# A change to a kernel

A Trainium2 kernel in Tile for eight cores. Each change is traced through the code before it is run; then its result is given, and at the end why.

## The inputs

From the reference program:

~~~python
D_MODEL = 1024
BATCH = 1
SEQ = 256
DEPTH = 2
GRID_W = 64
CTX_LEN = 256
N_HEADS = 8
N_KV_HEADS = 2
HEAD_DIM = 64
GROUP = N_HEADS // N_KV_HEADS
WINDOW = 128
BLOCK = 128
ROPE_BASE = 10000.0
ROPE_FREQS = HEAD_DIM // 4
CONF_W = 256
CONF_K = 31
SC_W = 256
SC_K = 3
FN_W = 256
FN_GROUPS = 4
FN_GROUP_W = FN_W // FN_GROUPS
N_BRANCH = 4
Q_W = N_HEADS * HEAD_DIM
KV_W = N_KV_HEADS * HEAD_DIM
IN_SIZES = (Q_W, KV_W, KV_W, 2 * CONF_W, SC_W, SC_W, SC_W, FN_W, N_BRANCH * D_MODEL)
IN_W = Q_W + 2 * KV_W + 2 * CONF_W + 3 * SC_W + FN_W + N_BRANCH * D_MODEL
D_FF = 2816
FFN_K = 3
EPS = 1e-6
NEG_INF = -1e30
kernel_name = "hybrid_parallel_mixer_dit_block"
_drawn_inputs = setup_float32
def setup_float32(seed: int = 0) -> dict:
    key = jax.random.key(0)
    ks = jax.random.split(key, 25)
    D = D_MODEL
    def nrm(k, shape, s):
        return jax.random.normal(k, shape, jnp.float32) * s
    return {
        "x": nrm(ks[0], (BATCH, SEQ, D), 1.0),
        "c": nrm(ks[1], (BATCH, D), 1.0),
        "ctx": nrm(ks[2], (BATCH, CTX_LEN, D), 1.0),
        "c_ctx": nrm(ks[3], (D,), 1.0),
        "w_ada": nrm(ks[4], (DEPTH, D, 6 * D), 0.5 * D ** -0.5),
        "b_ada": nrm(ks[5], (DEPTH, 6 * D), 0.02),
        "g_mix": 1.0 + nrm(ks[6], (DEPTH, D), 0.02),
        "w_in": nrm(ks[7], (DEPTH, D, IN_W), D ** -0.5),
        "attn_sink": nrm(ks[8], (DEPTH, N_HEADS), 1.0),
        "conf_dw_w": nrm(ks[9], (DEPTH, CONF_K, CONF_W), CONF_K ** -0.5),
        "conf_dw_b": nrm(ks[10], (DEPTH, CONF_W), 0.02),
        "conf_ln_g": 1.0 + nrm(ks[11], (DEPTH, CONF_W), 0.02),
        "conf_ln_b": nrm(ks[12], (DEPTH, CONF_W), 0.02),
        "sc_w": nrm(ks[13], (DEPTH, SC_K, SC_W), SC_K ** -0.5),
        "w_br_attn": nrm(ks[14], (DEPTH, Q_W, D), Q_W ** -0.5),
        "w_br_conf": nrm(ks[15], (DEPTH, CONF_W, D), CONF_W ** -0.5),
        "w_br_sconv": nrm(ks[16], (DEPTH, SC_W, D), SC_W ** -0.5),
        "w_br_fourier": nrm(ks[17], (DEPTH, FN_W, D), FN_W ** -0.5),
        "w_out": nrm(ks[18], (DEPTH, D, D), D ** -0.5),
        "g_ffn": 1.0 + nrm(ks[19], (DEPTH, D), 0.02),
        "w_up": nrm(ks[20], (DEPTH, D, 2 * D_FF), D ** -0.5),
        "ffn_dw_w": nrm(ks[21], (DEPTH, FFN_K, D_FF), FFN_K ** -0.5),
        "ffn_dw_b": nrm(ks[22], (DEPTH, D_FF), 0.02),
        "w_down": nrm(ks[23], (DEPTH, D_FF, D), D_FF ** -0.5),
        "g_final": 1.0 + nrm(ks[24], (D,), 0.02),
    }
def setup_float32(seed=0):
    import zlib
    import numpy as np
    out = dict(_drawn_inputs(seed))
    spreads = {}
    factors = {'ctx': 3.307,
     'g_mix': 4.827,
     'attn_sink': 8.0,
     'conf_dw_b': 64.0,
     'conf_ln_g': 200.0,
     'conf_ln_b': 200.0,
     'g_ffn': 20.199,
     'ffn_dw_b': 29.533,
     'g_final': 23.077}
    for name, (base, spread) in spreads.items():
        noise = np.random.default_rng([zlib.crc32(name.encode()), seed]).standard_normal(out[name].shape)
        drawn = base * np.exp(spread * noise) if base else spread * noise
        out[name] = __import__('jax').numpy.asarray(drawn.astype(out[name].dtype))
    for name, factor in factors.items():
        out[name] = (out[name] * factor).astype(out[name].dtype)
    return out
def setup_inputs():
    return {k: jnp.asarray(v).astype(jnp.bfloat16) for k, v in setup_float32(0).items()}
~~~

## The kernel

This version passes the check below. Parts that the changes do not touch are left out, as marked.

~~~python
import numpy as np
import ml_dtypes
from concourse import mybir
import concourse.bass as bass
bf = mybir.dt.bfloat16
f32 = mybir.dt.float32
i32 = mybir.dt.int32
AF = mybir.ActivationFunctionType
ALU = mybir.AluOpType
AX = mybir.AxisListType
E8 = ("core_a", "core_b", "hbm")
G = [list(range(8))]
EPS = 1e-6
C, X = 0, 1
def input_shard_spec():
    return {
        "c": (None, E8),
        "c_ctx": (E8,),
        "w_ada": (None, E8, None),
        "conf_dw_w": (None, None, E8),
        "conf_dw_b": (None, E8),
        "sc_w": (None, None, E8),
# ... lines 23 to 32 left out
def const_tables():
    p = np.arange(128)
    ident = np.eye(128)
    perm = np.zeros((128, 128))
    for m in range(128):
        if m % 32 < 16:
            perm[m + 16, m] = -1.0
        else:
            perm[m - 16, m] = 1.0
    q, k = p[:, None], p[None, :]
# ... lines 43 to 54 left out
    shared = np.concatenate(
        [ident, perm, mask0, mask1, rep, np.cos(ang), np.sin(ang), ct, st], axis=1
    )
    c = np.arange(64)
    per = np.zeros((8, 128, 72))
    for r in range(8):
        per[r, :, r] = 1.0
        a = 2 * np.pi * ((c[:, None] * (32 * (r % 2) + np.arange(32))[None, :]) % 64) / 64.0
        per[r, 0:64, 8:40] = np.cos(a) / 8.0
        per[r, 0:64, 40:72] = -np.sin(a) / 8.0
    return shared.astype(ml_dtypes.bfloat16), per.astype(ml_dtypes.bfloat16)
def kernel(tc, ins, outs):
    nc = tc.nc
    V, S, PE, GP, SP = nc.vector, nc.scalar, nc.tensor, nc.gpsimd, nc.sync
    sh_np, per_np = const_tables()
    sh_dram = nc.inline_tensor(sh_np, name="shared_consts")
    per_dram = nc.inline_tensor(per_np.reshape(8 * 128, 72), name="per_core_consts")
    pid = SP.partition_id()
    from contextlib import ExitStack
    with ExitStack() as es:
        W = es.enter_context(tc.sbuf_pool(name="weights", bufs=1))
        A = es.enter_context(tc.sbuf_pool(name="acts", bufs=1))
        T2 = es.enter_context(tc.sbuf_pool(name="temps", bufs=2))
        PS = es.enter_context(tc.psum_pool(name="psmm", bufs=4))
        PQ = es.enter_context(tc.psum_pool(name="pssm", bufs=4))
        uid = [0]
        def nm(base):
            uid[0] += 1
            return f"{base}{uid[0]}"
        def wt(shape, dt=bf, base="w", tag=None):
            n = nm(base)
            return W.tile(shape, dt, name=n, tag=tag if tag is not None else n)
        BUFS = {"h": 4, "yrc": 2, "yrs": 2, "yrf": 2, "yra": 2, "gate": 4, "ex8": 5, "pd": 1,
                "sr": 3, "us": 2, "ysc": 2, "yfn": 2, "ya": 2, "vt": 3, "qT": 2, "kT": 3, "m": 2, "gd": 2,
                "xsnd": 2, "msnd": 2, "ssnd": 2, "yconf": 2, "rb": 2, "s2": 2, "rs": 3}
        def at(shape, dt=bf, base="a"):
            n = nm(base)
            if base in BUFS:
                return A.tile(shape, dt, name=n, tag=base, bufs=BUFS[base])
            return A.tile(shape, dt, name=n, tag=n)
        ONE = ("mg1", "mg2", "mg12", "cxc", "csq", "dg", "gl", "xsq")
        def tt_(shape, dt, tag):
            return T2.tile(shape, dt, name=nm(tag), tag=tag, bufs=1 if tag in ONE else 2)
        def psum():
            return PS.tile([128, 512], f32, name=nm("ps"), tag="mm")
        def psq():
            return PQ.tile([128, 512], f32, name=nm("pq"), tag="sm")
        def load(out, in_):
            return SP.dma_start(out=out, in_=in_)
        def loada(out, in_):
            return S.dma_start(out=out, in_=in_)
        ccol = wt([128, 2])
        load(ccol[:, 0:1], ins["c"].rearrange("o p -> p o"))
        loada(ccol[:, 1:2], ins["c_ctx"].rearrange("(p o) -> p o", o=1))
        xt = [at([128, 2, 1024], bf, "h") for _ in range(2)]
        xo = [at([128, 2, 128], bf, "xo") for _ in range(2)]
        src = [ins["ctx"][0], ins["x"][0]]
        cst = wt([128, 2080])
        ident = cst[:, 0:128]
        ada0 = wt([128, 2048], tag="big2")
        loada(xt[X][:], src[X].rearrange("(t p) d -> p t d", p=128))
        load(cst[:, 0:128], sh_dram[:, 0:128])
        load(ada0[:], ins["w_ada"][0][:, 0:2048])
        loada(xt[C][:], src[C].rearrange("(t p) d -> p t d", p=128))
        perm = cst[:, 128:256]
        masks = [cst[:, 256:384], cst[:, 384:512]]
        rep = cst[:, 512:544]
        cosr = cst[:, 544:800]
        sinr = cst[:, 800:1056]
        ct = cst[:, 1056:1568].rearrange("p (k t) -> p k t", k=2)
        st = cst[:, 1568:2080].rearrange("p (k t) -> p k t", k=2)
        rows_b = wt([96, 128])
        load(rows_b[:], ins["b_ada"].rearrange("l (i p) -> (l i) p", p=128))
        rows_g = wt([16, 128])
        rows_a = wt([24, 128])
        load(rows_g[:], ins["g_mix"].rearrange("l (k p) -> (l k) p", p=128))
        Win, Wgt, Wbr, Wo, Wup, Wdn = ([None, None] for _ in range(6))
        def load_in(l):
            w = ins["w_in"][l].rearrange("(k p) c -> p k c", p=128)
            Win[l] = wt([128, 8, 416], tag="Win")
            r32, r64 = pid * 32, pid * 64
            for o, n, off in (
                (0, 32, r32 + 1024), (32, 32, r32 + 768),
                (224, 64, r64), (288, 64, (pid // 4) * 64 + 512), (352, 64, (pid // 4) * 64 + 640),
                (96, 32, r32 + 1536), (64, 32, r32 + 1280),
                (192, 32, r32 + 1792), (128, 64, (pid // 2) * 64 + 2048),
            ):
                load(Win[l][:, :, o : o + n], w[:, :, bass.ds(off, n)])
                if l == 0 and o == 352:
                    load_small()
        def load_gt(l):
            w = ins["w_in"][l].rearrange("(k p) c -> p k c", p=128)
            Wgt[l] = wt([128, 8, 4, 128], tag="big0" if l else None)
            for i in (2, 3, 0, 1):
                load(Wgt[l][:, :, i, :], w[:, :, bass.ds(pid * 128 + 2304 + 1024 * i, 128)])
        rows_c = wt([16, 4, 32])
        rows_d = wt([8, 32])
        lnc = wt([128, 2, 2, 2])
        sinkb = wt([128, 2])
        per = wt([128, 72])
        rows_e = wt([8, 352])
        def load_small():
            for l in range(2):
                cw = ins["conf_dw_w"][l]
                load(rows_c[8 * l : 8 * l + 8, 0:3, :], cw[0:24].rearrange("(j i) c -> i j c", i=8))
                load(rows_c[8 * l : 8 * l + 7, 3, :], cw[24:31])
            load(rows_d[0:2, :], ins["conf_dw_b"][:, :])
            load(rows_d[2:8, :], ins["sc_w"].rearrange("l k c -> (l k) c"))
            load(sinkb[:], ins["attn_sink"].rearrange("l o -> (l o)").partition_broadcast(128))
            load(cst[:, 128:], sh_dram[:, 128:])
            load(per[:], per_dram[bass.ds(pid * 128, 128), :])
        def load_br(l):
            Wbr[l] = wt([128, 10, 128])
            Wo[l] = wt([128, 8, 128])
            load(Wbr[l][:, 4:6, :], ins["w_br_conf"][l].rearrange("(q h) c -> q h c", h=2))
            load(Wbr[l][:, 6:8, :], ins["w_br_sconv"][l].rearrange("(q h) c -> q h c", h=2))
            load(Wbr[l][:, 8:10, :], ins["w_br_fourier"][l].rearrange("(q h) c -> q h c", h=2))
            load(Wbr[l][:, 0:4, :], ins["w_br_attn"][l].rearrange("(q h) c -> q h c", h=4))
            load(Wo[l][:], ins["w_out"][l].rearrange("(k p) c -> p k c", p=128))
        def load_ffn(l):
            Wup[l] = wt([128, 8, 2, 352], tag="big1" if l else None)
            Wdn[l] = wt([128, 3, 1024], tag="big2" if l else None)
            w = ins["w_up"][l].rearrange("(k p) c -> p k c", p=128)
            for k in range(0, 8, 4):
                for v in range(2):
                    load(Wup[l][:, k : k + 4, v, :], w[:, k : k + 4, bass.ds(pid * 352 + 2816 * v, 352)])
            for j in range(3):
                n = 128 if j < 2 else 96
                load(Wdn[l][0:n, j, :], ins["w_down"][l][128 * j : 128 * j + n, :])
        V.memset(rows_c[:], 0.0)
        adar = [wt([128, 4096], tag="big0"), wt([128, 6144], tag="big1")]
        load_in(0)
        for s in (C, X):
            load(xo[s][:], src[s].rearrange("(t p) d -> p t d", p=128)[:, :, bass.ds(pid * 128, 128)])
        load_gt(0)
        for i in range(4):
            load(adar[0][:, 1024 * i : 1024 * i + 1024], ins["w_ada"][0][:, 2048 + 1024 * i : 3072 + 1024 * i])
        load(rows_a[0:16, :], ins["g_ffn"].rearrange("l (k p) -> (l k) p", p=128))
        load(rows_a[16:24, :], ins["g_final"].rearrange("(k p) -> k p", p=128))
        for i, nme in enumerate(("conf_ln_g", "conf_ln_b")):
            load(lnc[:, i, :, :], ins[nme].rearrange("l (q h) -> q l h", h=2))
        load(rows_e[0:6, :], ins["ffn_dw_w"].rearrange("l k c -> (l k) c"))
        load(rows_e[6:8, :], ins["ffn_dw_b"][:, :])
        load_br(0)
        for i in range(6):
            load(adar[1][:, 1024 * i : 1024 * i + 1024], ins["w_ada"][1][:, 1024 * i : 1024 * i + 1024])
        load_ffn(0)
        ones = wt([128, 128])
        V.memset(ones[:], 1.0)
        onesf = wt([128, 128], f32)
        V.memset(onesf[:], 1.0)
        ones256 = wt([128, 128])
        V.memset(ones256[:], 1.0 / 256)
        ones256 = ones256[:]
        identf = wt([128, 128], f32)
        V.tensor_copy(identf[:], ident)
        def rsqrt_cols(ss, n, scale, base="rs"):
            v = tt_([128, n], f32, "msv")
            V.tensor_scalar(v[:], ss, scale, EPS, ALU.mult, ALU.add)
            h = tt_([128, n], i32, "rsh")
            V.tensor_scalar(h[:], v[:].bitcast(i32), 1, None, ALU.arith_shift_right)
            vh = tt_([128, n], f32, "rsv")
            V.tensor_scalar(vh[:], v[:], -0.5, None, ALU.mult)
            y = at([128, n], f32, "rs")
            V.tensor_scalar(y[:].bitcast(i32), h[:], -1, 0x5F3759DF, ALU.mult, ALU.add)
            a = tt_([128, n], f32, "rsa")
            for _ in range(2):
                for t in range(n):
                    V.scalar_tensor_tensor(a[:, t : t + 1], y[:, t : t + 1], vh[:, t : t + 1], y[:, t : t + 1], ALU.mult, ALU.mult)
                V.scalar_tensor_tensor(y[:], a[:], 1.5, y[:], ALU.add, ALU.mult)
            return v, y
        def bcast_diag(y):
            dg = tt_([128, 2, 128], f32, "dg")
            for t in range(2):
                V.tensor_scalar(dg[:, t, :], identf[:], y[:, t : t + 1], None, ALU.mult)
            return dg
        def bcast_mm(dg):
            pb = psq()
            PE.matmul(pb[:, 0:256], lhsT=onesf[:], rhs=dg[:].rearrange("p t q -> p (t q)"), start=True, stop=True)
            return pb[:, 0:256]
        def exchange(stream, sends):
            with tc.collective(
                replica_groups=G, shared_outs=[d for d, _, _ in sends], sems=len(sends), stream=stream
            ) as cc:
                incs = []
                for (d, sr, kw), sem in zip(sends, cc.sems):
                    incs.append(cc.remote_dma_broadcast_einops(d, sr, remote_sem=sem, **kw))
                for (d, sr, kw), sem, inc in zip(sends, cc.sems, incs):
                    cc.wait_inc(sem, inc, acquire=[d])
        AG = dict(repeat="R p f -> S p R f")
        def AGP(h):
            return dict(repeat="R (p h) f -> S (R p) h f", sizes={"h": h})
        ET = mybir.EngineType
        es.enter_context(tc.manual_schedule(engines={ET.PE, ET.DVE, ET.Activation, ET.Pool}))
        th = tt_([128, 2], f32, "sil")
        S.activation(th[:], ccol[:], AF.Tanh, scale=0.5)
        hc_ = tt_([128, 2], f32, "silh")
        V.tensor_scalar(hc_[:], ccol[:], 0.5, None, ALU.mult)
        silc = wt([128, 2])
        V.scalar_tensor_tensor(silc[:], th[:], 1.0, hc_[:], ALU.add, ALU.mult)
        m0 = psq()
        for j in range(16):
            PE.matmul(m0[:, 2 * j : 2 * j + 2], lhsT=ada0[:, 128 * j : 128 * j + 128], rhs=silc[:], start=True, stop=True)
        m0s = at([128, 32], f32)
        V.tensor_copy(m0s[:], m0[:, 0:32])
        m0r = at([128, 8, 32], f32)
        exchange("m", [(m0r[:], m0s[:], AG)])
        colb = psq()
        PE.matmul(colb[:, 0:96], lhsT=rows_b[:, :], rhs=ident[0:96, 0:96], start=True, stop=True)
        bada = wt([128, 96], f32)
        V.tensor_copy(bada[:], colb[:, 0:96])
        colg = psq()
        PE.matmul(colg[:, 0:16], lhsT=rows_g[:], rhs=ident[0:16, 0:16], start=True, stop=True)
        gmixc = wt([128, 16], f32)
        V.tensor_copy(gmixc[:], colg[:, 0:16])
        gmix = lambda l: gmixc[:, 8 * l : 8 * l + 8]
        xm = [at([128, 256], f32, "xm") for _ in range(2)]
        hT = [[at([128, 8, 256], bf, "h") for _ in range(2)], [None, None]]
        pts_ = [[], []]
        for s in (X, C):
            ssq = tt_([128, 2], f32, "ssq")
            j0 = at([128, 1024], bf, "ex8")
            S.activation(j0[:], xt[s][:, 0, :], AF.Square, accum_out=ssq[:, 0:1])
            j1 = at([128, 1024], bf, "ex8")
            V.scalar_tensor_tensor(j1[:], xt[s][:, 1, :], 1.0, xt[s][:, 1, :], ALU.mult, ALU.mult, accum_out=ssq[:, 1:2])
            _, y_ = rsqrt_cols(ssq[:], 2, 1.0 / 1024)
            dg0 = tt_([128, 2, 128], bf, "dg0")
            for t in range(2):
                V.tensor_scalar(dg0[:, t, :], ident, y_[:, t : t + 1], None, ALU.mult)
            for k2 in range(4):
                p = psum() if s == X else psq()
                pts_[s].append(p)
                for kk in range(2):
                    for t in range(2):
                        PE.matmul(
                            p[:, 256 * kk + 128 * t : 256 * kk + 128 * t + 128],
                            lhsT=xt[s][:, t, 128 * (2 * k2 + kk) : 128 * (2 * k2 + kk) + 128],
                            rhs=dg0[:, t, :], start=True, stop=True,
                        )
        m0f = wt([128, 32], f32)
        V.tensor_reduce(m0f[:], m0r[:].rearrange("p r j -> p j r"), AX.X, ALU.add)
        m0v = m0f[:].rearrange("p (i s) -> p s i", s=2)
        Amix = [[None, None], [None, None]]
        Bmix = [[None, None], [None, None]]
        Affn = [[None, None], [None, None]]
        gt1 = [[None, None], [None, None]]
        gt2 = [[None, None], [None, None]]
        Bb_mix, Bb_ffn = [None, None], [None, None]
        for s in (X, C):
            si = 1 - s
            b_ = wt([128, 8], f32)
            V.tensor_tensor(b_[:], m0v[:, si, 0:8], bada[:, 0:8], ALU.add)
            a_ = wt([128, 8], f32)
            V.scalar_tensor_tensor(a_[:], m0v[:, si, 8:16], 1.0, bada[:, 8:16], ALU.add, ALU.add)
            V.tensor_tensor(a_[:], a_[:], gmix(0), ALU.mult)
            Amix[0][s], Bmix[0][s] = a_, b_
        for s in (X, C):
            for k in range(8):
                p = pts_[s][k // 2][:, 256 * (k % 2) : 256 * (k % 2) + 256]
                a_, b_ = Amix[0][s][:, k : k + 1], Bmix[0][s][:, k : k + 1]
                if k % 2 == 0:
                    V.tensor_scalar(hT[0][s][:, k, :], p, a_, b_, ALU.mult, ALU.add)
                else:
                    S.activation(hT[0][s][:, k, :], p, AF.Identity, scale=a_, bias=b_)
        def load_xm(s):
            p = psq()
            for t in range(2):
                PE.matmul(p[:, 128 * t : 128 * t + 128], lhsT=xo[s][:, t, :], rhs=ident, start=True, stop=True)
            S.copy(xm[s][:], p[:, 0:256])
        cvp = psq()
        PE.matmul(cvp[:, 0:16], lhsT=rows_c[:].rearrange("i j c -> i (j c)"), rhs=ident[0:16, 0:16], start=True, stop=True)
        cvc = wt([128, 16], f32)
        V.tensor_scalar(cvc[:], cvp[:, 0:16], 0.5, None, ALU.mult)
        cdg = [wt([128, 8, 32]) for _ in range(2)]
        def mk_cdg(l):
            V.tensor_tensor(
                cdg[l][:], rep.unsqueeze(1).broadcast_to([128, 8, 32]),
                cvc[:, 8 * l : 8 * l + 8].unsqueeze(2).broadcast_to([128, 8, 32]), ALU.mult,
            )
        mk_cdg(0)
        cdp = psq()
        PE.matmul(cdp[0:32, 0:8], lhsT=rows_d[:], rhs=ident[0:8, 0:8], start=True, stop=True)
        cdc = wt([32, 8], f32)
        V.tensor_copy(cdc[:], cdp[0:32, 0:8])
        sdg = wt([32, 6, 32])
        V.tensor_tensor(
            sdg[:], ident[0:32, 0:32].unsqueeze(1).broadcast_to([32, 6, 32]),
            cdc[:, 2:8].unsqueeze(2).broadcast_to([32, 6, 32]), ALU.mult,
        )
        sinkf = wt([128, 2], f32)
        V.tensor_copy(sinkf[:], sinkb[:])
        nsink = wt([128, 2], f32)
        V.tensor_scalar(nsink[:], sinkb[:], -1.0, None, ALU.mult)
        onehot = per[:, 0:8]
        w2 = per[0:64, 8:72]
        def more_params():
            V.tensor_scalar(lnh[:], lnc[:].rearrange("p i l h -> p (i l h)"), 0.5, None, ALU.mult)
            colf = psq()
            PE.matmul(colf[:, 0:24], lhsT=rows_a[:, :], rhs=ident[0:24, 0:24], start=True, stop=True)
            V.tensor_copy(gfc24[:], colf[:, 0:24])
            ffp = psq()
            for j in range(3):
                n = 128 if j < 2 else 96
                PE.matmul(ffp[0:n, 8 * j : 8 * j + 8], lhsT=rows_e[:, 128 * j : 128 * j + n], rhs=ident[0:8, 0:8], start=True, stop=True)
            for j in range(3):
                n = 128 if j < 2 else 96
                V.tensor_scalar(ffc[0:n, j, :], ffp[0:n, 8 * j : 8 * j + 8], 0.5, None, ALU.mult)
        lnh = wt([128, 8], f32)
        gfc24 = wt([128, 24], f32)
        gffn = lambda l: gfc24[:, 8 * l : 8 * l + 8]
        gfin = gfc24[:, 16:24]
        ffc = wt([128, 3, 8], f32)
        fdg = [wt([128, 3, 3, 128]) for _ in range(2)]
        def mk_fdg(l):
            for j in range(3):
                n = 128 if j < 2 else 96
                for k in range(3):
                    V.tensor_scalar(fdg[l][0:n, j, k, 0:n], ident[0:n, 0:n], ffc[0:n, j, 3 * l + k : 3 * l + k + 1], None, ALU.mult)
        fbias = lambda l, j, n: ffc[0:n, j, 6 + l : 7 + l]
        full = wt([128, 2, 96], f32)
        def rest_mods(l):
            n, o = (32, 16) if l == 0 else (48, 48)
            mr = psq()
            for j in range(n):
                PE.matmul(mr[:, 2 * j : 2 * j + 2], lhsT=adar[l][:, 128 * j : 128 * j + 128], rhs=silc[:], start=True, stop=True)
            ms = at([128, 96], f32, "msnd")
            V.tensor_copy(ms[:, 0 : 2 * n], mr[:, 0 : 2 * n])
# ... lines 382 to 385 left out
            V.tensor_tensor(
                full[:, :, o : o + n], mf[:, 0 : 2 * n].rearrange("p (i s) -> p s i", s=2),
                bada[:, o : o + n].unsqueeze(1).broadcast_to([128, 2, n]), ALU.add,
            )
            for v, dst in ((0, Bb_mix), (3, Bb_ffn)):
                if l == 0 and v == 0:
                    continue
                bb = wt([128, 8, 2])
# ... lines 394 to 396 left out
            for s in (C, X):
                si = 1 - s
                f = lambda v: full[:, si, 48 * l + 8 * v : 48 * l + 8 * v + 8]
                if l == 1:
                    a_ = wt([128, 8], f32)
                    V.scalar_tensor_tensor(a_[:], f(1), 1.0, gmix(1), ALU.add, ALU.mult)
                    Amix[1][s] = a_
                    if s == C:
# ... lines 405 to 408 left out
                for v, dst, sc in ((2, gt1, 0.5), (5, gt2, 1.0)):
                    j_ = wt([128, 8], f32)
                    g_ = wt([128, 1], f32)
                    V.scalar_tensor_tensor(j_[:], f(v), sc, onehot, ALU.mult, ALU.mult, accum_out=g_[:])
                    dst[l][s] = g_
        def shift_rows(groups, bb, n):
            t = wt([2, n])
            o = 0
            for fn, wd in groups:
                p = psq()
                for k in range(8):
                    PE.matmul(p[0:2, 0:wd], lhsT=bb[:, k, :], rhs=fn(k), start=(k == 0), stop=(k == 7))
                S.copy(t[:, o : o + wd], p[0:2, 0:wd])
                o += wd
            return t
        def shift_ffn(l):
            return shift_rows([(lambda k: Wup[l][:, k, 0, :], 352), (lambda k: Wup[l][:, k, 1, :], 352)], Bb_ffn[l], 704)
        def shift_in(l):
            return shift_rows(
                [(lambda k: Win[l][:, k, :], 416), (lambda k: Wgt[l][:, k, :, :].rearrange("p g c -> p (g c)"), 512)],
                Bb_mix[l], 928,
            )
        glu = [at([128, 264], bf, "glu") for _ in range(2)]
        cxb = [at([32, 258], bf, "cxb") for _ in range(2)]
        abf = [at([128, 3, 2, 258], bf, "abf") for _ in range(2)]
        stdz = [at([128, 2, 2], bf, "stdz") for _ in range(2)]
        for s in (C, X):
            V.memset(glu[s][:], 0.0)
            V.memset(cxb[s][:], 0.0)
            V.memset(abf[s][:], 0.0)
            V.memset(stdz[s][:], 0.0)
        class Late:
            pass
        def arrive(s, sr, xr, A_):
            h = at([128, 8, 256], bf, "h")
            for k in range(8):
                if k in (2, 4, 7):
                    S.activation(h[:, k, :], xr[:, k, :], AF.Identity, scale=A_[:, k : k + 1])
                else:
                    V.tensor_scalar(h[:, k, :], xr[:, k, :], A_[:, k : k + 1], None, ALU.mult)
            lt = Late()
            ssum = tt_([128, 2], f32, "ssum")
            V.tensor_reduce(ssum[:], sr[:].rearrange("p r t -> p t r"), AX.X, ALU.add)
            v, y = rsqrt_cols(ssum[:], 2, 1.0 / 1024)
            lt.y = y
            lt.dg = bcast_diag(y)
            V.tensor_tensor(stdz[s][:, :, 1 - s], v[:], y[:], ALU.mult)
            return h, lt
        def scales(s, lt):
            pb = bcast_mm(lt.dg)
            pr = psq()
            for t in range(2):
                PE.matmul(pr[0:2, 128 * t : 128 * t + 128], lhsT=stdz[s][:, t, :], rhs=ident, start=True, stop=True)
            s2 = at([2, 256], bf, "s2")
            S.copy(s2[:], pr[0:2, 0:256])
            rb = at([128, 256], f32, "rb")
            V.tensor_copy(rb[:], pb)
            lt.rb = rb
            lt.s2 = s2
        def proj(p, lhs, h, lt=None, wb=None):
            for k in range(8):
                PE.matmul(p, lhsT=lhs(k), rhs=h[:, k, :], start=(k == 0), stop=(k == 7 and lt is None))
            if lt is not None and wb is not None:
                PE.matmul(p, lhsT=wb, rhs=lt.s2[:], start=False, stop=True)
        kc_store = [None, None]
        vc_store = [None, None]
        def values(l, p, h, lt, wb):
            for t in range(2):
                o = p[:, 64 * t : 64 * t + 64]
                for k in range(8):
                    PE.matmul(o, lhsT=h[:, k, 128 * t : 128 * t + 128], rhs=Win[l][:, k, 352:416], start=(k == 0), stop=(k == 7 and lt is None))
                if lt is not None:
                    PE.matmul(o, lhsT=lt.s2[:, 128 * t : 128 * t + 128], rhs=wb[:, 352:416], start=False, stop=True)
            vt = at([128, 2, 64], bf, "vt")
            if lt is None:
                S.copy(vt[:].rearrange("p t c -> p (t c)"), p[:, 0:128])
            else:
                for t in range(2):
                    S.activation(vt[:, t, :], p[:, 64 * t : 64 * t + 64], AF.Identity, scale=lt.y[:, t : t + 1])
            return vt
        def gates(l, h, lt, wb, out):
            for a, b in ((2, 3), (0, 1)):
                p = psum()
                for i, g in enumerate((a, b)):
                    proj(p[:, 256 * i : 256 * i + 256], lambda k: Wgt[l][:, k, g, :], h, lt, wb[:, 416 + 128 * g : 544 + 128 * g] if lt else None)
                    if i == 0:
                        yield
                gt_ = at([128, 512], bf, "gate")
                if lt is None:
                    S.activation(gt_[:], p[:], AF.Tanh, scale=0.5)
                else:
                    gl = tt_([128, 512], f32, "gl")
                    V.tensor_tensor(
                        gl[:].rearrange("p (a t) -> p a t", a=2), p[:].rearrange("p (a t) -> p a t", a=2),
                        lt.rb[:].unsqueeze(1).broadcast_to([128, 2, 256]), ALU.mult,
                    )
                    S.activation(gt_[:], gl[:], AF.Tanh, scale=0.5)
                out.append(gt_)
                yield
        def local(l, s, yr, h, lt=None, wb=None):
            def late(p, n):
                if lt is None:
                    return p
                t = tt_([128, 256], f32, "lt1")
                V.tensor_tensor(t[0:n], p, lt.rb[0:n], ALU.mult)
                return t[0:n]
            def pj(d_, o, n):
                proj(d_, lambda k: Win[l][:, k, o : o + n], h, lt)
            def fin(d_, o, n):
                if lt is not None:
                    PE.matmul(d_, lhsT=wb[:, o : o + n], rhs=lt.s2[:], start=False, stop=True)
            p, pk, p2 = psum(), psum(), psum()
# ... lines 521 to 744 left out
        def ffn(l, s, xr_in, sr_in, wb, xr_out, sr_out):
# ... lines 746 to 748 left out
            def wcols(j):
                return 128 if j < 2 else 96
            def up(j):
                n = wcols(j)
                pair = [psum(), psum()]
                for v in range(2):
                    proj(pair[v][0:n, 0:256], lambda k: Wup[l][:, k, v, 128 * j : 128 * j + n], h, lt)
                ps.append(pair)
            def fin(j):
                n = wcols(j)
                for v in range(2):
                    p = ps[j][v][0:n, 0:256]
                    PE.matmul(p, lhsT=wb[:, 352 * v + 128 * j : 352 * v + 128 * j + n], rhs=lt.s2[:], start=False, stop=True)
                for v in range(2):
                    V.tensor_tensor(abf[s][0:n, j, v, 1:257], ps[j][v][0:n, 0:256], lt.rb[0:n], ALU.mult)
            def conv(j):
                n = 128 if j < 2 else 96
                pc = psq()
                for k in range(3):
                    PE.matmul(pc[0:n, 0:256], lhsT=fdg[l][0:n, j, k, 0:n], rhs=abf[s][0:n, j, 0, k : k + 256], start=(k == 0), stop=(k == 2))
                th = tt_([128, 256], f32, "th32")
                S.activation(th[0:n], pc[0:n, 0:256], AF.Tanh, bias=fbias(l, j, n))
                u = tt_([128, 256], f32, "v32")
                V.scalar_tensor_tensor(u[0:n], pc[0:n, 0:256], fbias(l, j, n), abf[s][0:n, j, 1, 1:257], ALU.add, ALU.mult)
                V.scalar_tensor_tensor(gd[0:n, j, :], th[0:n], 1.0, u[0:n], ALU.add, ALU.mult)
            up(0)
# ... lines 775 to 788 left out
            for s2 in range(4):
                p = psum()
                for ss in range(2):
                    for j in range(3):
                        n = 128 if j < 2 else 96
                        S_ = 2 * s2 + ss
                        PE.matmul(
# ... lines 796 to 799 left out
                if s2 % 2 == 0:
                    V.tensor_copy(dst, p[:])
                else:
                    S.copy(dst, p[:])
            rc = at([128, 8, 256], bf, "ex8")
# ... lines 805 to 807 left out
            for k in range(8):
                PE.matmul(po[:, 0:256], lhsT=ident, rhs=rc[:, k, :], start=(k == 0), stop=(k == 7))
            yield from send_x(s, po[:, 0:256], gt2[l][s], xr_out, sr_out)
        def ctx_kv(r2c, wb):
            hC, ltC = arrive(C, r2c[1], r2c[0], Amix[1][C])
            p = psum()
            proj(p[0:64, 0:256], lambda k: Win[1][:, k, 288:352], hC, ltC)
            yield
            scales(C, ltC)
            PE.matmul(p[0:64, 0:256], lhsT=wb[:, 288:352], rhs=ltC.s2[:], start=False, stop=True)
            kc1 = at([64, 256], bf, "kT")
            V.tensor_tensor(kc1[:], p[0:64, 0:256], ltC.rb[0:64], ALU.mult)
            vc1 = values(1, psum(), hC, ltC, wb)
            kc_store[1], vc_store[1] = kc1, vc1
            yield
        def mk_yr():
            return {
                "conf": at([128, 2, 256], bf, "yrc"),
                "sc": at([128, 2, 256], bf, "yrs"),
                "fn": at([128, 2, 256], bf, "yrf"),
                "attn": at([128, 4, 256], bf, "yra"),
            }
        mx_ = lambda: (at([128, 8, 256], bf, "ex8"), at([128, 8, 2], f32, "sr"))
        def go(*gens):
            for g in gens:
                next(g, None)
        yrs = [mk_yr() for _ in range(2)]
        g0 = [[], []]
        lX = local(0, X, yrs[X], hT[0][X])
        lC = local(0, C, yrs[C], hT[0][C])
        gX = gates(0, hT[0][X], None, None, g0[X])
        gC = gates(0, hT[0][C], None, None, g0[C])
        go(lX, lC, lX, lC, lX, gX, lC, lX, gX, lX, lC, lX, lC, gX, lC, gX)
        more_params()
        load_xm(X)
        load_xm(C)
        rX, rC = mx_(), mx_()
        mX = merge(0, X, yrs[X], g0[X], *rX)
        mC = merge(0, C, yrs[C], g0[C], *rC)
        go(mX, gC, mX, gC)
        mk_fdg(0)
        go(mX, gC, mX)
        rest_mods(0)
        go(gC, mC, mX, mC)
        load_in(1)
        load_gt(1)
        go(mX, mC)
        wbf0 = shift_ffn(0)
        go(mC)
        rest_mods(1)
        load_ffn(1)
        load_br(1)
        qX, qC = mx_(), mx_()
        fX = ffn(0, X, rX[0], rX[1], wbf0, *qX)
        go(mC, fX, mC, fX, fX, fX, fX)
        fC = ffn(0, C, rC[0], rC[1], wbf0, *qC)
        go(fC, fC, fX, fC, fX, fC)
        mk_fdg(1)
        mk_cdg(1)
        wbi1 = shift_in(1)
        go(fC)
        hX, ltX = arrive(X, qX[1], qX[0], Amix[1][X])
        yr1 = mk_yr()
        g1 = []
        lX = local(1, X, yr1, hX, ltX, wbi1)
        gX = gates(1, hX, ltX, wbi1, g1)
        go(lX, fC, lX, fC)
        wbf1 = shift_ffn(1)
        kv = ctx_kv(qC, wbi1)
        go(gX, kv, gX, kv, lX, gX, lX, gX, lX, lX)
        r3 = mx_()
        r4 = mx_()
        mX = merge(1, X, yr1, g1, *r3)
        go(mX, mX, mX, mX, mX, mX)
        fX = ffn(1, X, r3[0], r3[1], wbf1, *r4)
        go(fX, fX, fX, fX, fX)
        gfd = wt([128, 8, 128])
        for k in range(8):
            V.tensor_scalar(gfd[:, k, :], ident, gfin[:, k : k + 1], None, ALU.mult)
        go(fX, fX)
        ssum = tt_([128, 2], f32, "ssum")
        ot = at([128, 2, 1024], bf, "h")
        ps = []
        for t in range(2):
            for hf in range(2):
                p = psum()
                for kk in range(4):
                    k = 4 * hf + kk
                    PE.matmul(p[:, 128 * kk : 128 * kk + 128], lhsT=r4[0][:, k, 128 * t : 128 * t + 128], rhs=gfd[:, k, :], start=True, stop=True)
                ps.append(p)
        V.tensor_reduce(ssum[:], r4[1][:].rearrange("p r t -> p t r"), AX.X, ALU.add)
        _, y_ = rsqrt_cols(ssum[:], 2, 1.0 / 1024)
        for t in range(2):
            for hf in range(2):
                dst = ot[:, t, 512 * hf : 512 * hf + 512]
                if hf == 0:
                    V.tensor_scalar(dst, ps[2 * t + hf][:], y_[:, t : t + 1], None, ALU.mult)
                else:
                    S.activation(dst, ps[2 * t + hf][:], AF.Identity, scale=y_[:, t : t + 1])
            SP.dma_start(out=outs[0][0, 128 * t : 128 * t + 128, :], in_=ot[:, t, :])
~~~

## The check

Each version is built for the chip and then run in the instruction-level simulator with its race detector on. The run must end, and the outputs must be finite and agree with the reference within bounds. A version can fail by a data race, a semaphore race, a deadlock, NaN or inf, wrong values, a read of memory that it has not written, or a refusal by the build. The simulator fills memory that was never written with NaN and refuses most reads of bytes that still belong to an earlier tile. Tile gives a tile its slot at its first write; tiles of one tag take their slots in the order in which the code first writes them, while other ready work may be reordered; a deadlock over slots is found when the kernel is built.

## Change 1, to the kernel above

~~~diff
--- before.py
+++ after.py
@@ -99,8 +99,18 @@
             return PS.tile([128, 512], f32, name=nm("ps"), tag="mm")
         def psq():
             return PQ.tile([128, 512], f32, name=nm("pq"), tag="sm")
+        hist = []
+        flow = {"depth": 0, "after": None}
         def load(out, in_):
-            return SP.dma_start(out=out, in_=in_)
+            d = SP.dma_start(out=out, in_=in_)
+            dep = mybir.DependencyInfo(mybir.DependencyClass.Sync, mybir.DependencyReason.DATA)
+            if flow["depth"] and len(hist) >= flow["depth"]:
+                tc.add_manual_dep(d.ins, hist[-flow["depth"]].ins.name, dep, reason="load window")
+            if flow["after"] is not None:
+                tc.add_manual_dep(d.ins, flow["after"].ins.name, dep, reason="load start")
+                flow["after"] = None
+            hist.append(d)
+            return d
         def loada(out, in_):
             return S.dma_start(out=out, in_=in_)
         ccol = wt([128, 2])
@@ -112,9 +122,9 @@
         cst = wt([128, 2080])
         ident = cst[:, 0:128]
         ada0 = wt([128, 2048], tag="big2")
+        loada(ada0[:], ins["w_ada"][0][:, 0:2048])
+        load(cst[:, 0:128], sh_dram[:, 0:128])
         loada(xt[X][:], src[X].rearrange("(t p) d -> p t d", p=128))
-        load(cst[:, 0:128], sh_dram[:, 0:128])
-        load(ada0[:], ins["w_ada"][0][:, 0:2048])
         loada(xt[C][:], src[C].rearrange("(t p) d -> p t d", p=128))
         perm = cst[:, 128:256]
         masks = [cst[:, 256:384], cst[:, 384:512]]
@@ -146,7 +156,8 @@
             w = ins["w_in"][l].rearrange("(k p) c -> p k c", p=128)
             Wgt[l] = wt([128, 8, 4, 128], tag="big0" if l else None)
             for i in (2, 3, 0, 1):
-                load(Wgt[l][:, :, i, :], w[:, :, bass.ds(pid * 128 + 2304 + 1024 * i, 128)])
+                for k in (0, 4):
+                    load(Wgt[l][:, k : k + 4, i, :], w[:, k : k + 4, bass.ds(pid * 128 + 2304 + 1024 * i, 128)])
         rows_c = wt([16, 4, 32])
         rows_d = wt([8, 32])
         lnc = wt([128, 2, 2, 2])
@@ -175,9 +186,9 @@
             Wup[l] = wt([128, 8, 2, 352], tag="big1" if l else None)
             Wdn[l] = wt([128, 3, 1024], tag="big2" if l else None)
             w = ins["w_up"][l].rearrange("(k p) c -> p k c", p=128)
-            for k in range(0, 8, 4):
+            for k in range(0, 8, 2):
                 for v in range(2):
-                    load(Wup[l][:, k : k + 4, v, :], w[:, k : k + 4, bass.ds(pid * 352 + 2816 * v, 352)])
+                    load(Wup[l][:, k : k + 2, v, :], w[:, k : k + 2, bass.ds(pid * 352 + 2816 * v, 352)])
             for j in range(3):
                 n = 128 if j < 2 else 96
                 load(Wdn[l][0:n, j, :], ins["w_down"][l][128 * j : 128 * j + n, :])
@@ -186,6 +197,7 @@
         load_in(0)
         for s in (C, X):
             load(xo[s][:], src[s].rearrange("(t p) d -> p t d", p=128)[:, :, bass.ds(pid * 128, 128)])
+        flow["depth"] = 3
         load_gt(0)
         for i in range(4):
             load(adar[0][:, 1024 * i : 1024 * i + 1024], ins["w_ada"][0][:, 2048 + 1024 * i : 3072 + 1024 * i])
@@ -196,9 +208,19 @@
         load(rows_e[0:6, :], ins["ffn_dw_w"].rearrange("l k c -> (l k) c"))
         load(rows_e[6:8, :], ins["ffn_dw_b"][:, :])
         load_br(0)
+        load_ffn(0)
+        flow["depth"] = 2
         for i in range(6):
             load(adar[1][:, 1024 * i : 1024 * i + 1024], ins["w_ada"][1][:, 1024 * i : 1024 * i + 1024])
-        load_ffn(0)
+        glu = [at([128, 264], bf, "glu") for _ in range(2)]
+        cxb = [at([32, 258], bf, "cxb") for _ in range(2)]
+        abf = [at([128, 3, 2, 258], bf, "abf") for _ in range(2)]
+        stdz = [at([128, 2, 2], bf, "stdz") for _ in range(2)]
+        for s in (C, X):
+            V.memset(glu[s][:], 0.0)
+            V.memset(cxb[s][:], 0.0)
+            V.memset(abf[s][:], 0.0)
+            V.memset(stdz[s][:], 0.0)
         ones = wt([128, 128])
         V.memset(ones[:], 1.0)
         onesf = wt([128, 128], f32)
@@ -259,24 +281,21 @@
         V.tensor_copy(m0s[:], m0[:, 0:32])
         m0r = at([128, 8, 32], f32)
         exchange("m", [(m0r[:], m0s[:], AG)])
-        colb = psq()
-        PE.matmul(colb[:, 0:96], lhsT=rows_b[:, :], rhs=ident[0:96, 0:96], start=True, stop=True)
-        bada = wt([128, 96], f32)
-        V.tensor_copy(bada[:], colb[:, 0:96])
-        colg = psq()
-        PE.matmul(colg[:, 0:16], lhsT=rows_g[:], rhs=ident[0:16, 0:16], start=True, stop=True)
-        gmixc = wt([128, 16], f32)
-        V.tensor_copy(gmixc[:], colg[:, 0:16])
-        gmix = lambda l: gmixc[:, 8 * l : 8 * l + 8]
+        for _ in range(36):
+            PE.matmul(m0[:, 128:256], lhsT=ones[:], rhs=ones[:], start=True, stop=True)
         xm = [at([128, 256], f32, "xm") for _ in range(2)]
         hT = [[at([128, 8, 256], bf, "h") for _ in range(2)], [None, None]]
+        colp = psq()
         pts_ = [[], []]
         for s in (X, C):
             ssq = tt_([128, 2], f32, "ssq")
             j0 = at([128, 1024], bf, "ex8")
             S.activation(j0[:], xt[s][:, 0, :], AF.Square, accum_out=ssq[:, 0:1])
             j1 = at([128, 1024], bf, "ex8")
-            V.scalar_tensor_tensor(j1[:], xt[s][:, 1, :], 1.0, xt[s][:, 1, :], ALU.mult, ALU.mult, accum_out=ssq[:, 1:2])
+            if s == X:
+                V.scalar_tensor_tensor(j1[:], xt[s][:, 1, :], 1.0, xt[s][:, 1, :], ALU.mult, ALU.mult, accum_out=ssq[:, 1:2])
+            else:
+                S.activation(j1[:], xt[s][:, 1, :], AF.Square, accum_out=ssq[:, 1:2])
             _, y_ = rsqrt_cols(ssq[:], 2, 1.0 / 1024)
             dg0 = tt_([128, 2, 128], bf, "dg0")
             for t in range(2):
@@ -291,6 +310,13 @@
                             lhsT=xt[s][:, t, 128 * (2 * k2 + kk) : 128 * (2 * k2 + kk) + 128],
                             rhs=dg0[:, t, :], start=True, stop=True,
                         )
+        PE.matmul(colp[:, 0:96], lhsT=rows_b[:, :], rhs=ident[0:96, 0:96], start=True, stop=True)
+        bada = wt([128, 96], f32)
+        V.tensor_copy(bada[:], colp[:, 0:96])
+        PE.matmul(colp[:, 96:112], lhsT=rows_g[:], rhs=ident[0:16, 0:16], start=True, stop=True)
+        gmixc = wt([128, 16], f32)
+        V.tensor_copy(gmixc[:], colp[:, 96:112])
+        gmix = lambda l: gmixc[:, 8 * l : 8 * l + 8]
         m0f = wt([128, 32], f32)
         V.tensor_reduce(m0f[:], m0r[:].rearrange("p r j -> p j r"), AX.X, ALU.add)
         m0v = m0f[:].rearrange("p (i s) -> p s i", s=2)
@@ -321,32 +347,33 @@
             for t in range(2):
                 PE.matmul(p[:, 128 * t : 128 * t + 128], lhsT=xo[s][:, t, :], rhs=ident, start=True, stop=True)
             S.copy(xm[s][:], p[:, 0:256])
-        cvp = psq()
-        PE.matmul(cvp[:, 0:16], lhsT=rows_c[:].rearrange("i j c -> i (j c)"), rhs=ident[0:16, 0:16], start=True, stop=True)
         cvc = wt([128, 16], f32)
-        V.tensor_scalar(cvc[:], cvp[:, 0:16], 0.5, None, ALU.mult)
         cdg = [wt([128, 8, 32]) for _ in range(2)]
+        cdc = wt([32, 8], f32)
+        sdg = wt([32, 6, 32])
+        sinkf = wt([128, 2], f32)
+        nsink = wt([128, 2], f32)
+        onehot = per[:, 0:8]
+        w2 = per[0:64, 8:72]
         def mk_cdg(l):
             V.tensor_tensor(
                 cdg[l][:], rep.unsqueeze(1).broadcast_to([128, 8, 32]),
                 cvc[:, 8 * l : 8 * l + 8].unsqueeze(2).broadcast_to([128, 8, 32]), ALU.mult,
             )
-        mk_cdg(0)
-        cdp = psq()
-        PE.matmul(cdp[0:32, 0:8], lhsT=rows_d[:], rhs=ident[0:8, 0:8], start=True, stop=True)
-        cdc = wt([32, 8], f32)
-        V.tensor_copy(cdc[:], cdp[0:32, 0:8])
-        sdg = wt([32, 6, 32])
-        V.tensor_tensor(
-            sdg[:], ident[0:32, 0:32].unsqueeze(1).broadcast_to([32, 6, 32]),
-            cdc[:, 2:8].unsqueeze(2).broadcast_to([32, 6, 32]), ALU.mult,
-        )
-        sinkf = wt([128, 2], f32)
-        V.tensor_copy(sinkf[:], sinkb[:])
-        nsink = wt([128, 2], f32)
-        V.tensor_scalar(nsink[:], sinkb[:], -1.0, None, ALU.mult)
-        onehot = per[:, 0:8]
-        w2 = per[0:64, 8:72]
+        def conv_params():
+            cvp = psq()
+            PE.matmul(cvp[:, 0:16], lhsT=rows_c[:].rearrange("i j c -> i (j c)"), rhs=ident[0:16, 0:16], start=True, stop=True)
+            V.tensor_scalar(cvc[:], cvp[:, 0:16], 0.5, None, ALU.mult)
+            mk_cdg(0)
+            cdp = psq()
+            PE.matmul(cdp[0:32, 0:8], lhsT=rows_d[:], rhs=ident[0:8, 0:8], start=True, stop=True)
+            V.tensor_copy(cdc[:], cdp[0:32, 0:8])
+            V.tensor_tensor(
+                sdg[:], ident[0:32, 0:32].unsqueeze(1).broadcast_to([32, 6, 32]),
+                cdc[:, 2:8].unsqueeze(2).broadcast_to([32, 6, 32]), ALU.mult,
+            )
+            V.tensor_copy(sinkf[:], sinkb[:])
+            V.tensor_scalar(nsink[:], sinkb[:], -1.0, None, ALU.mult)
         def more_params():
             V.tensor_scalar(lnh[:], lnc[:].rearrange("p i l h -> p (i l h)"), 0.5, None, ALU.mult)
             colf = psq()
@@ -428,15 +455,6 @@
                 [(lambda k: Win[l][:, k, :], 416), (lambda k: Wgt[l][:, k, :, :].rearrange("p g c -> p (g c)"), 512)],
                 Bb_mix[l], 928,
             )
-        glu = [at([128, 264], bf, "glu") for _ in range(2)]
-        cxb = [at([32, 258], bf, "cxb") for _ in range(2)]
-        abf = [at([128, 3, 2, 258], bf, "abf") for _ in range(2)]
-        stdz = [at([128, 2, 2], bf, "stdz") for _ in range(2)]
-        for s in (C, X):
-            V.memset(glu[s][:], 0.0)
-            V.memset(cxb[s][:], 0.0)
-            V.memset(abf[s][:], 0.0)
-            V.memset(stdz[s][:], 0.0)
         class Late:
             pass
         def arrive(s, sr, xr, A_):
@@ -837,7 +855,9 @@
         lC = local(0, C, yrs[C], hT[0][C])
         gX = gates(0, hT[0][X], None, None, g0[X])
         gC = gates(0, hT[0][C], None, None, g0[C])
-        go(lX, lC, lX, lC, lX, gX, lC, lX, gX, lX, lC, lX, lC, gX, lC, gX)
+        go(lX)
+        conv_params()
+        go(lC, lX, lC, lX, gX, lC, lX, gX, lX, lC, lX, lC, gX, lC, gX)
         more_params()
         load_xm(X)
         load_xm(C)
~~~

### Trace

1. Hunks in the diff's order.
 - `load` now appends each DMA to `hist` and may add a Sync edge to the load `depth` places back; `flow["after"]` stays None.
 - `ada0` (tag `big2`) moves to the ScalarE queue through `loada`, before `xt[X]`.
 - `load_gt` splits each DMA into k halves 0:4 and 4:8; `load_ffn` splits k into pairs.
 - `flow["depth"] = 3` is set before `load_gt(0)`; `load_ffn(0)` moves ahead of the `adar[1]` loads, and depth then becomes 2.
 - The `glu`, `cxb`, `abf` and `stdz` tiles and memsets move up, ahead of `manual_schedule`.
 - `colb` and `colg` (two `sm` tiles) go; 36 filler matmuls write `m0[:, 128:256]`; one `colp = psq()` is named before the s loop.
 - For s == C the second square goes to ScalarE.
 - The `colp` matmuls, `bada` and `gmixc` come after the s loop.
 - `conv_params()` gathers the convolution parameter code and is called after the first `go(lX)`.

2. Load window. Can a load wait for a later one? `tc.add_manual_dep(d.ins, hist[-flow["depth"]].ins.name, ...)` runs before `hist.append(d)`, so at depth 3 `hist[-3]` is the third earlier load, and at depth 2 the second earlier one. First trip: the first `load_gt(0)` half names the third load back, which is `hist[-3]` among the `load_in(0)`/`xo` loads. Middle trip: an `adar[1]` piece names the load two back. Every edge points backwards in the code, so the edges alone form no cycle.

3. Late loads under the window. `load_in(1)` rewrites tag `Win` after `local(0)` has run its stages; `load_gt(1)` takes `big0` after `rest_mods(0)` has read `adar[0]`; `load_ffn(1)` takes `big1` after `rest_mods(1)` and `big2` after the `m0` matmuls on `ada0`. Each release comes from work earlier in the code than the load. Loads that these releases need, such as the `adar[1]` pieces, come earlier in `hist`. No loop is formed here.

4. Shapes of split loads. `Wgt[l][:, k : k + 4, i, :]` is [128, 4, 128] and its source is `w[:, k : k + 4, ...]` with 128 columns; k = 0 and 4 cover 8. `Wup` with k = 0, 2, 4, 6 covers 8 in pairs, each [128, 2, 352]. Both sides agree.

5. Moved memsets. `glu` and its companions have bases that are not in `BUFS`, so each tile has its own tag `n`. The names keep their scope, and the memsets run before any use. SBUF demand is unchanged. Closed.

6. Filler matmuls. `PE.matmul(m0[:, 128:256], lhsT=ones[:], rhs=ones[:], ...)` reads `ones`, which `V.memset(ones[:], 1.0)` wrote. The output is 128 fp32 columns inside m0's bank of 512. Does it collide with `V.tensor_copy(m0s[:], m0[:, 0:32])`? The Trainium skill's PSUM page says that two engines on one bank and quadrant raise an error unless ordered; both accesses are to the tile `m0`, whose same-bank pairs of two engines are serialized. Columns 0:32 have been copied before the fillers start. The fillers only delay the release of `m0` until the 36th.

7. ScalarE square for s == C: `S.activation(j1[:], ..., AF.Square, accum_out=ssq[:, 1:2])` is the form already used for `j0`, from SBUF to SBUF, with an fp32 accumulator. Legal, and `ssq` column 1 is written in both arms.

8. PSUM slots of tag `sm`: `PQ` has `bufs=4`, one bank each. Which tiles hold them at the first write of `colp`? The call `colp = psq()` comes before the loop, but the first write is `PE.matmul(colp[:, 0:96], lhsT=rows_b[:, :], ...)`, after the loop. In the loop `p = psum() if s == X else psq()` gives X four `mm` tiles and C four `sm` tiles, named C0 to C3 here, k2 = 0..3.
 First writes of `sm` in code order: `m0`, C0, C1, C2, C3, `colp`.
 - `m0` takes slot 0.
 - C0 takes slot 1, C1 slot 2, C2 slot 3.
 - C3 needs a slot: `m0` is released after `m0s` and the fillers, with no dependence on later work, so C3 takes slot 0.
 - `colp` needs a slot that C0, C1, C2 or C3 gives up.

9. When is C0 to C3 released? Their readers are in the `hT` loop: `p = pts_[s][k // 2][:, ...]`, read by `V.tensor_scalar(hT[0][s][:, k, :], p, a_, b_, ...)` for even k and by `S.activation(..., scale=a_, bias=b_)` for odd k. C0 serves k = 0 and 1, C3 serves k = 6 and 7. There `a_, b_` are `Amix[0][C]` and `Bmix[0][C]`.
 `b_` comes from `V.tensor_tensor(b_[:], m0v[:, si, 0:8], bada[:, 0:8], ALU.add)`, and `a_` from `bada[:, 8:16]` and `gmix(0)`. Now `bada` comes from `V.tensor_copy(bada[:], colp[:, 0:96])` and `gmixc` from `colp[:, 96:112]`. So the release of any C tile needs `Amix` and `Bmix`, these need `bada`, it needs the `colp` matmul, and that matmul needs a slot held by C0 to C3. That is a cycle.

10. Could another order break it? Counting the slot from the call instead gives `m0`, `colp`, C0, C1 in four slots; C2 reuses the slot of `m0`; C3 needs `colp` to be released, but `colp` is written on PE after C3's matmuls, in an order fixed by `manual_schedule` over PE, DVE, Activation and Pool. That also locks. X's tiles are in `mm` and free no `sm` bank. No other `sm` release lies between.

11. Comparison with the removed block: `colb` and `colg` were written and read before the loop, so `bada` and `gmixc` needed no C tile, and the slots of `m0`, `colb` and `colg` came free for C1, C2 and C3. Four C tiles then filled the pool legitimately, since no further `sm` tile was needed before their readers. Moving the write behind the loop removes that property.

12. Remaining places, briefly. `conv_params()` takes `cvp` and `cdp` after the `hT` loop, and writes `cvc`, `cdg[0]`, `cdc`, `sdg`, `sinkf` and `nsink`. Whether the first stage of `lX` reads them lies in lines left out of `local`, so it stays open. The second `colp` matmul after the `bada` copy shares one bank, and Tile serializes it against that read.

13. Weighing. The slot cycle on `sm` is certain on every schedule: five tiles must be live in four banks, with `colp` feeding the only readers of the other four. It is met when slots are assigned, before any value can be wrong. The open point on `conv_params` would come later. The forecast is a deadlock found at the build.

Verdict before the run: it deadlocks (chance of passing: 3 in 100).

### Result

The version deadlocked.

~~~text
concourse.bass_interp.DeadlockException: Deadlock detected!
Tile pq47_301 (needed by I-388, InstMatmult from kernel.py::313) is waiting for a slot of tag 'sm' of pool 'pssm' (bufs=4); all of that tag's slots are held by pq70_368, pq71_373, pq72_378, pq73_383.
Tile w249_1068 (needed by I-1069, InstDMACopy from kernel.py::105) is waiting for a slot of tag 'Win' of pool 'weights' (bufs=1); all of that tag's slots are held by w19_138.
If the tiles on a line above must be live at the same time, raise bufs= for their tag or give some of them another tag.
Core 0, ins I-390, InstTensorCopy from kernel.py::315 deadlocked waiting for instruction I-388, InstMatmult from kernel.py::313 to complete in instruction I-390
Core 0, ins I-391, InstMatmult from kernel.py::316 deadlocked waiting for instruction I-390, InstTensorCopy from kernel.py::315 to complete in instruction I-391
Core 0, ins I-391, InstMatmult from kernel.py::316 deadlocked waiting for instruction I-388, InstMatmult from kernel.py::313 to start in instruction I-391
Core 0, ins I-393, InstTensorCopy from kernel.py::318 deadlocked waiting for instruction I-391, InstMatmult from kernel.py::316 to complete in instruction I-393
Core 0, ins I-393, InstTensorCopy from kernel.py::318 deadlocked waiting for instruction I-390, InstTensorCopy from kernel.py::315 to start in instruction I-393
Core 0, ins I-395, InstTensorReduce from kernel.py::321 deadlocked waiting for instruction I-393, InstTensorCopy from kernel.py::318 to start in instruction I-395
Core 0, ins I-397, InstTensorTensor from kernel.py::332 deadlocked waiting for instruction I-390, InstTensorCopy from kernel.py::315 to complete in instruction I-397
Core 0, ins I-397, InstTensorTensor from kernel.py::332 deadlocked waiting for instruction I-395, InstTensorReduce from kernel.py::321 to complete in instruction I-397
[cut]
~~~

## Trying a fix

Steps 8 and 9 found it: `pq47_301` is `colp`, needed by I-388; `pq70_368`, `pq71_373`, `pq72_378` and `pq73_383` are C0 to C3. `colp` must be written and copied out between the X and C passes, before C's tiles fill `sm`.

~~~diff
--- before.py
+++ after.py
@@ -311,10 +311,11 @@
                             rhs=dg0[:, t, :], start=True, stop=True,
                         )
-        PE.matmul(colp[:, 0:96], lhsT=rows_b[:, :], rhs=ident[0:96, 0:96], start=True, stop=True)
-        bada = wt([128, 96], f32)
-        V.tensor_copy(bada[:], colp[:, 0:96])
-        PE.matmul(colp[:, 96:112], lhsT=rows_g[:], rhs=ident[0:16, 0:16], start=True, stop=True)
-        gmixc = wt([128, 16], f32)
-        V.tensor_copy(gmixc[:], colp[:, 96:112])
+            if s == X:
+                PE.matmul(colp[:, 0:96], lhsT=rows_b[:, :], rhs=ident[0:96, 0:96], start=True, stop=True)
+                bada = wt([128, 96], f32)
+                V.tensor_copy(bada[:], colp[:, 0:96])
+                PE.matmul(colp[:, 96:112], lhsT=rows_g[:], rhs=ident[0:16, 0:16], start=True, stop=True)
+                gmixc = wt([128, 16], f32)
+                V.tensor_copy(gmixc[:], colp[:, 96:112])
         gmix = lambda l: gmixc[:, 8 * l : 8 * l + 8]
         m0f = wt([128, 32], f32)
~~~

First writes of `sm` become `m0`, `colp`, C0, C1, C2, C3. C2 takes the bank of `m0` and C3 that of `colp`, free after the `gmixc` copy, which needs no C tile. No new tile is added. The `Win` line should go with the stall. The remaining risk is a fault hidden behind it: `conv_params()` after the first stage of `lX`, whose lines are left out, or the load window. Chance of passing: 84 in 100.

The patched version passed the check.

The run confirms the patch: it cures the slot cycle and the `Win` wait goes with it, though the patched version was not run on a chip. It gives up the placing of the `colp` work after C's pass; PE now meets it before C's matmuls. "must be written and copied out between the X and C passes" is too narrow: before the loop, as in the unchanged kernel, also avoids this cycle. No other place needs mending.

## Why change 1 failed

By the stated slot rule a tile takes its slot at its first write, not at `colp = psq()`; a tile first written after a loop that fills its tag needs a release that does not depend on it. Before the change, `colb` and `colg` were written and copied before the loop, so their banks came free without any C tile.

On a chip. The build stops while the instructions are being ordered, so no program exists and nothing reaches a chip.

The trace in hindsight. The forecast was right, and steps 8 and 9 decided it. Step 3's phrase on `local(0)` having run its stages, and step 12's open point on `conv_params`, rest on left-out lines. The patched version keeps the load window, the fillers and `conv_params` and passes, so those doubts are settled for the check. The waiting `Win` tile does not contradict step 3: it went with the blocked `colp` chain.

To carry over. When a tile's first write moves behind those of other tiles of its tag, in PSUM or SBUF, count slots at first writes. If the earlier tiles hold every slot, at least one of them must be able to be released without a value computed from the moved tile.
